# A change to a kernel

A Trainium2 kernel in raw Bass. Each change is traced through the code before it is run; then its result is given, and at the end why.

## The inputs

From the reference program:

~~~python
D_MODEL = 1024
BATCH = 1
SEQ = 128
DEPTH = 2
DEC_BATCH = 1
DEC_SEQ = 128
PAST_LEN = 128
GRID_W = 64
ROPE_BASE = 10000.0
HEAD_DIM = 64
A_HEADS = 6
A_KV_HEADS = 2
A_GROUP = A_HEADS // A_KV_HEADS
WINDOW = 128
WBLK = 128
B_HEADS = 4
NA_KH = 8
NA_KW = 16
C_HEADS = 6
C_Q_RANK = 256
C_KV_RANK = 128
C_NOPE = 64
C_ROPE = 32
C_V = 64
MIX_W = (A_HEADS + B_HEADS + C_HEADS) * HEAD_DIM
IN_WIDTHS = (A_HEADS * HEAD_DIM, A_KV_HEADS * HEAD_DIM, A_KV_HEADS * HEAD_DIM,
             B_HEADS * HEAD_DIM, B_HEADS * HEAD_DIM, B_HEADS * HEAD_DIM,
             C_Q_RANK, C_KV_RANK, C_ROPE)
IN_COLS = sum(IN_WIDTHS)
HEAD_SCALE = HEAD_DIM ** -0.5
C_SCALE = (C_NOPE + C_ROPE) ** -0.5
QBLK = 128
N_EXPERTS = 64
TOP_K = 6
MOE_GROUPS = 8
MOE_TOPK_GROUPS = 4
D_EXPERT = 256
D_SHARED = 256
ROUTED_SCALE = 2.5
MOE_BLK = 128
NEG = -1e30
EPS = 1e-6
kernel_name = "hybrid_dit_prefix_step"
~~~

The reference program's inputs, by name, type and shape:

~~~text
x_prompt: float32 [1, 128, 1024]
x_sample: float32 [1, 128, 1024]
cache_a_k: float32 [1, 2, 128, 2, 64]
cache_a_v: float32 [1, 2, 128, 2, 64]
cache_b_k: float32 [1, 2, 128, 4, 64]
cache_b_v: float32 [1, 2, 128, 4, 64]
cache_c_kv: float32 [1, 2, 128, 128]
cache_c_krope: float32 [1, 2, 128, 32]
c: float32 [1, 1024]
c_ctx: float32 [1024]
norm1_g: float32 [2, 1024]
norm2_g: float32 [2, 1024]
w_ada: float32 [2, 1024, 6144]
b_ada: float32 [2, 6144]
w_in: float32 [2, 1024, 1824]
a_sink: float32 [2, 6]
b_rpb: float32 [2, 4, 15, 31]
c_q_norm_g: float32 [2, 256]
c_w_uq: float32 [2, 256, 576]
c_kv_norm_g: float32 [2, 128]
c_w_ukv: float32 [2, 128, 768]
w_out: float32 [2, 1024, 1024]
router_w: float32 [2, 1024, 64]
router_bias: float32 [2, 64]
exp_w_gate: float32 [2, 64, 1024, 256]
exp_w_up: float32 [2, 64, 1024, 256]
exp_w_down: float32 [2, 64, 256, 1024]
sh_w_gate: float32 [2, 1024, 256]
sh_w_up: float32 [2, 1024, 256]
sh_w_down: float32 [2, 256, 1024]
final_norm_g: float32 [1024]
~~~

## The kernel

This version passes the check below. Parts that the changes do not touch are left out, as marked.

~~~python
from contextlib import ExitStack
import numpy as np
import concourse.bass as bass
from concourse import mybir
F32 = mybir.dt.float32
BF16 = mybir.dt.bfloat16
I32 = mybir.dt.int32
ALU = mybir.AluOpType
ACT = mybir.ActivationFunctionType
AX = mybir.AxisListType
P = 128
DEPTH, D, T = 2, 1024, 128
KD = D // P
NG = 2
# ... lines 15 to 21 left out
O_QA, O_KA, O_VA, O_QB, O_KB, O_VB, O_CQ, O_CKV, O_KR, IN_COLS = OFF
NZ = IN_COLS // 4
HEAD_SCALE = HD ** -0.5
C_SCALE = CD ** -0.5
# ... lines 26 to 29 left out
E, TOP_K, GROUPS, TOP_G, DE = 64, 6, 8, 4, 256
PER = E // GROUPS
ROUTED_SCALE = 2.5
XU = 32
NU = E + XU + 2
FEW = {"S": 1, "D": 2, "Q": 4}
# ... lines 36 to 39 left out
LOOP = 10
SHARED = (6, 8, 9)
PLAN = 2
# ... lines 43 to 59 left out
    for i, (kind, u) in enumerate(ORDER):
# ... lines 61 to 73 left out
    place, before, holds = [], [], {}
# ... lines 75 to 127 left out
    for kind, u in ORDER:
# ... lines 129 to 133 left out
def backbone(nc, I, consts, skew, rows, O):
    y_prompt, y_sample, new_ak, new_av, new_bk, new_bv, new_ckv, new_kr = O
    ctx = ExitStack()
    with ctx:
# ... lines 138 to 151 left out
        def sem(name):
            return ctx.enter_context(nc.semaphore(name))
        ring_buf = sb("ring", [P, NSLOT * SLOT])
        ring = ring_buf[:].rearrange("p (q w) -> p q w", q=NSLOT)
        xt = sb("xt", [P, KD, NG * T])
# ... lines 157 to 161 left out
        h2 = attn[:, 0:NG * D].rearrange("p (t d) -> p t d", t=NG)
# ... lines 163 to 167 left out
        csilu = sb("csilu", [P, KD, 32])
        ada_sb = sb("ada_sb", [P, 512])
        ctanh = sb("ctanh", [P, NG, KD])
# ... lines 171 to 173 left out
        ms = sb("ms", [P, NG])
        parts = sb("parts", [P, NG, 2])
        rs = sb("rs", [P, NG])
        rdiag = sb("rdiag", [P, NG, T])
        shr = sb("shr", [P, NG * E])
# ... lines 179 to 187 left out
        st = sb("st", [P, 4])
# ... lines 189 to 218 left out
        lg = score_view([NG, E])
        mask = shr[:].rearrange("p (t e) -> p t e", t=NG)
# ... lines 221 to 233 left out
        inr = count_view([E], XU)
# ... lines 235 to 240 left out
        key = list_view([3], E)
        kdiag = list_view([E], E)
        cmpk = list_view([E], E)
        place = list_view([2], E)
        ohr = list_view([E], E)
# ... lines 246 to 256 left out
        sa = moe_view([512])
        ysb = moe_view([D])
        sht = moe_view([2, NG * T])
        shift_rows = kt_buf[:, KEYT * KH * T - NG * D:]
        x1g = kt_buf[:, 0:KD * NG * T].rearrange("p (c n) -> p c n", c=KD)
        last_gains = heads[:, 0:D]
        root = rdiag
# ... lines 264 to 266 left out
        ps = ctx.enter_context(nc.psum_tensor("ps", [P, 8, 512], F32))
        ident = tbl[:, C_ID:C_ID + P]
        xview = ps[:, 0:4, :].rearrange("p b (c n) -> p (b c) n", c=2)
# ... lines 270 to 295 left out
        s_const = sem("s_const")
        s_x = sem("s_x")
        s_vec, s_more_vec = sem("s_vec"), sem("s_more_vec")
        s_small, s_gain, s_router = sem("s_small"), sem("s_gain"), sem("s_router")
        s_skew, s_bias = sem("s_skew"), sem("s_bias")
        s_shift = sem("s_shift")
        s_ring = [sem(f"s_ring{q}") for q in range(NSLOT)]
# ... lines 303 to 322 stand in the diff
            p = PLACE_OF[n]
            return (behind[l] * SLOT // CHUNK + p) % RCH if p < RCH else p
# ... lines 325 to 333 left out
        def down_of(c):
            return chunk(c).rearrange("p (k d) -> p k d", k=2)
# ... lines 336 to 342 left out
        def load_of(part, i, e):
            return LOADS.index((part, i, e))
# ... lines 345 to 400 left out
        def copy_set(eng, n, on_act):
            kind, i = head_sets[n]
            bank = (n + 2) % 6
            scale = 1.0
# ... lines 405 to 411 left out
            else:
                d, at = (P, i) if kind == "q" else (CD, PAIRS + i)
                scale = HEAD_SCALE if kind == "q" else C_SCALE
# ... lines 415 to 422 left out
        def _(sp):
# ... lines 424 to 469 left out
            for l in range(DEPTH):
# ... lines 471 to 522 left out
                        attention_loads(l)
                        router_loads(l)
                def load(part, e, c, there):
# ... lines 526 to 534 stand in the diff
                    for g, name in enumerate(("sh_w_gate", "sh_w_up")):
                        sp.dma_start(sh_gate_up[:, g], I[name][l].rearrange("(k p) f -> p k f", p=P)
                                     ).then_inc(s_shared, 16)
                for n in range(AHEAD):
# ... lines 539 to 544 left out
                    if p in (0, 3):
                        before = es[p // 3 - NSLOT]
                        sp.wait_ge(S["ada_mm"] if before[0] == "ada" else S["win_mm"],
# ... lines 548 to 550 left out
                    if p == 6:
                        sp.wait_ge(S["y_mm"], KD * (l + 1))
                    if p == WIDE_C:
                        sp.wait_ge(S["ssq"], 2 * l + 1)
# ... lines 555 to 561 left out
                for i, (kind, u) in enumerate(ORDER):
# ... lines 563 to 579 left out
                    if i == DOWN_LOAD:
# ... lines 581 to 583 left out
                        sp.dma_start(sh_down, I["sh_w_down"][l].rearrange("(k p) d -> p k d", p=P)).then_inc(s_shared, 16)
                    ids = []
                    waited = None
                    for part in PARTS:
                        halved = part == "down" and i == STEPS - 1
                        n = load_of(part, i, 0)
                        for e in range(FEW[kind]):
                            if BEFORE[n + e] is not None:
# ... lines 592 to 594 left out
                                    settle()
                                    waited = (part_b, step_b)
                            c = chunk_of(l, n + e)
# ... lines 598 to 609 stand in the diff
                sp.dma_start(y_prompt[0][:, h * 512:(h + 1) * 512], wide[:, 0, h * 512:(h + 1) * 512]).then_inc(s_y, 16)
                sp.wait_ge(S["fin_a"], h + 1)
                sp.dma_start(y_sample[0][:, h * 512:(h + 1) * 512], wide[:, 1, h * 512:(h + 1) * 512]).then_inc(s_y, 16)
# ... lines 613 to 615 left out
        def _(pool):
# ... lines 617 to 626 left out
            pool.memset(csilu[:], 0.0).then_inc(s_set, 1)
# ... lines 628 to 643 left out
                pool.tensor_tensor(rs[:], ms[:], mhalf[:, 0:NG], ALU.pow).then_inc(S["rs"], 1)
# ... lines 645 to 674 left out
                pool.tensor_tensor(rs[:], ms[:], mhalf[:, 0:NG], ALU.pow).then_inc(S["rs"], 1)
# ... lines 676 to 679 left out
            pool.tensor_tensor(rs[:], ms[:], mhalf[:, 0:NG], ALU.pow).then_inc(S["rs"], 1)
        @block.tensor
        def _(pe):
# ... lines 683 to 798 left out
            for l in range(DEPTH):
# ... lines 800 to 1018 left out
                for t in range(NG):
                    for c in range(KD):
                        pe.matmul(ps[:, 2 + 2 * t + c // 4, (c % 4) * P:(c % 4 + 1) * P], x1g[:, c, t * T:(t + 1) * T],
                                  ident, start=(c % 4 == 0), stop=False, is_transpose=True, skip_group_check=True)
                pe.wait_ge(s_shift, 32 * (l + 1))
                for t in range(NG):
                    pe.wait_ge(S["root"], 2 * l + t + 1)
                    for h in range(2):
                        last = pe.matmul(ps[:, 2 + 2 * t + h, :], root[:, t, :],
                                         shift_rows.rearrange("p (c g n) -> p g c n", c=KD, g=NG)[:, t, 4 * h:4 * h + 4, :],
                                         start=False, stop=True, skip_group_check=True)
                    last.then_inc(S["h2_s"], 1)
                unread(1, 1, 1)
                pe.wait_ge(S["mask"], l + 1)
                pe.matmul(ps[:, 6, 0:E], tbl[:, C_UP:C_UP + P], mask[:, 0, :], start=True, stop=True)
                pe.matmul(ps[:, 6, E:2 * E], tbl[:, C_UP:C_UP + P], mask[:, 1, :], start=True, stop=False)
                pe.matmul(ps[:, 6, E:2 * E], ones[:], mask[:, 0, :], start=False, stop=True)\
                    .then_inc(S["pos_mm"], 1)
                for i in range(NG):
# ... lines 1038 to 1050 stand in the diff
                        last = pe.transpose(ps[0:E, 6, i * T:(i + 1) * T], src, ident)
                    last.then_inc(S["exp_t"], 1)
                def slots_by_unit():
                    pe.wait_ge(S["exp_c"], l + 1)
                    for i in range(4):
                        last = pe.matmul(ps[:, 7, i * E:(i + 1) * E], by_expert[:, i * T:(i + 1) * T], ohr[:],
                                         start=True, stop=True)
                    last.then_inc(S["unit_mm"], 1)
                def shared_gate_up(t):
                    pe.wait_ge(s_shared, 48 * l + 48)
                    pe.wait_ge(S["htn"], l + 1)
# ... lines 1062 to 1075 left out
                def count_units():
                    pe.wait_ge(S["nb"], l + 1)
                    pe.matmul(ps[0:XU, 7, 128:128 + 2 * E], nbb[:, 0:XU], tbl[0:E, C_CUM:C_CUM + 2 * E],
                              start=True, stop=True).then_inc(S["cum_mm"], 1)
                def units_by_expert():
                    pe.wait_ge(S["inr"], l + 1)
                    pe.transpose(ps[0:E, 7, 0:XU], inr[:], ident[0:XU, 0:XU]).then_inc(S["one_t"], 1)
# ... lines 1083 to 1090 left out
                def gather(G):
                    pe.wait_ge(S["sel"], G + 1)
                    yield
                    for b in range(2):
                        for c in range(4 * b, 4 * b + 4):
                            for t in range(NG):
                                last = pe.matmul(ps[:, 4 + b, (c % 4) * P:(c % 4 + 1) * P],
                                                 h2[:, t, c * P:(c + 1) * P], pick[:, t, :],
                                                 start=(t == 0), stop=(t == NG - 1))
                        last.then_inc(S["ga" if b == 0 else "gb"], 1)
# ... lines 1101 to 1106 stand in the diff
                                n = load_of(part, i, e)
# ... lines 1108 to 1123 stand in the diff
                    for part, signal, b in (("gate", "gl", 6), ("up", "gu", 7)):
                        if end and b == 7:
                            add_step_before()
                            for _ in range(WARM_LAST):
                                pe.matmul(ps[:, 7, :], ident, tbl[:, 0:512], start=True, stop=True)
# ... lines 1129 to 1138 left out
                        if b == 7 and i == PLAN + 1:
                            pe.wait_ge(S["inr"], l + 1)
# ... lines 1141 to 1151 left out
                        last.then_inc(S[signal], 1)
# ... lines 1153 to 1160 left out
                    pe.wait_ge(S["sw"], G + 1)
                    pe.wait_ge(S["a"], J + 1)
                    for t in range(NG):
                        pe.transpose(ps[:, 7, t * T:(t + 1) * T], pickw[:, t, :], ident)
                    for c in range(2):
                        last = pe.transpose(ps[:, 7, 256 + c * P:256 + (c + 1) * P], act_[:, 0, c:DE:2], ident)
                    last.then_inc(S["tt"], 1)
                    if i == 0:
                        slots_by_expert()
                    if not end:
# ... lines 1171 to 1205 stand in the diff
                next(g)
                next(g)
                order_experts()
# ... lines 1209 to 1218 left out
                pe.wait_ge(S["xga"], done + (LOOP + l + 1))
                pe.wait_ge(S["xgb"], done + (LOOP + l + 1))
                pe.wait_ge(S["ya"], done + LOOP)
                pe.wait_ge(S["yb"], done + LOOP)
# ... lines 1223 to 1227 left out
            for i in range(4):
# ... lines 1229 to 1233 left out
                last.then_inc(S["x2_t"], 1)
        @block.scalar
        def _(act):
# ... lines 1237 to 1241 left out
            def squares(stream, at):
                for i in range(4):
                    act.wait_ge(stream, at + i + 1)
                    act.activation(wide[:].rearrange("p a b -> p (a b)")[:, i * 512:(i + 1) * 512],
                                   xt[:].rearrange("p a b -> p (a b)")[:, i * 512:(i + 1) * 512],
                                   ACT.Square).then_inc(S["sq"], 1)
            act.dma_start(ident, consts[:, C_ID:C_ID + P]).then_inc(s_const, 16)
            act.dma_start(vec_rows[V_C:V_C + KD, 0, :], I["c_ctx"].rearrange("(r p) -> r p", p=P)).then_inc(s_const, 16)
            act.dma_start(vec_rows[V_C + KD:V_B, 0, :], I["c"][0].rearrange("(r p) -> r p", p=P)).then_inc(s_const, 16)
            act.dma_start(vec_rows[V_B:V_N1, 0, :], I["b_ada"][0].rearrange("(r p) -> r p", p=P)).then_inc(s_vec, 16)
# ... lines 1252 to 1262 stand in the diff
            act.dma_start(tbl[:, 0:C_ID], consts[:, 0:C_ID]).then_inc(s_const, 16)
            act.dma_start(tbl[:, C_ID + P:], consts[:, C_ID + P:]).then_inc(s_const, 16)
            done = xdone = 0
            for l in range(DEPTH):
                mod = modl[:, l]
                if l:
                    squares(S["x2"], 4 * (l - 1))
                act.wait_ge(S["hn"], 2 * l + 1)
                act.wait_ge(S["mod"], 2 * l + 1)
                for c in range(4, KD):
                    for g in range(NG):
                        last = act.activation(ht[:, c, g * T:(g + 1) * T], ht[:, c, g * T:(g + 1) * T], ACT.Identity,
                                              scale=gs1[:, c, g:g + 1], bias=mod[:, c, g:g + 1])
                last.then_inc(S["ht_a"], 1)
                act.wait_ge(S["zl_mm"], l + 1)
                for t in range(NG):
                    act.activation(wide[:, t, 0:CQ], ps[:, 4 * t + 3, O_CQ - 3 * NZ:O_CKV - 3 * NZ], ACT.Square,
                                   accum_out=st[:, t:t + 1])
# ... lines 1281 to 1316 left out
                def key_copy(n):
                    act.wait_ge(S["p_t"], NSG * l + n + 1)
                    if n >= 2:
                        act.wait_ge(S["pv"], NPAIR * l + n // 2)
                    act.activation(pt[:, n % 2, :], ps[:, P_BANK[n % 2], :], ACT.Copy).then_inc(S["pt_c"], 1)
                probs(0)
                for n in range(NSG):
                    if n + 1 < NSG:
                        probs(n + 1)
                    if n == 0:
                        act.wait_ge(S["row_t"], l + 1)
                        act.activation(row16, ps[0:16, 6, 0:P], ACT.Copy)
                        for g in range(NG):
                            last = act.activation(row2[:, g * E:(g + 1) * E], ps[0:NG, 6, P:P + E], ACT.Copy,
                                                  scale=ident[0:NG, g:g + 1])
                        last.then_inc(S["row_c"], 1)
                    key_copy(n)
                for c in range(KD):
                    act.wait_ge(S["x1"], KD * l + c + 1)
                    o = (c % 4) * 256
# ... lines 1337 to 1343 stand in the diff
                act.wait_ge(s_out, 96 * (l + 1))
                for t in range(NG):
                    act.wait_ge(S["h2_s"], 2 * l + t + 1)
                    act.activation(h2[:, t, :].rearrange("p (b c a) -> p c a b", b=KD, c=KD),
                                   ps[:, 2 + 2 * t:4 + 2 * t, :].rearrange("p h (c a b) -> p (h c) a b", c=KD // 2, b=KD),
                                   ACT.Copy, scale=rs[:, t:t + 1]).then_inc(S["h2"], 1)
                def copy_second(G):
                    act.wait_ge(S["gb"], G + 1)
                    act.activation(xg[:, 4:8, :].rearrange("p a b -> p (a b)"), ps[:, 5, :], ACT.Copy)\
                        .then_inc(S["xgb"], 1)
                def step(J, G, shared=None, end=False):
                    act.wait_ge(S["gl"], J + 1)
                    if shared is not None:
                        act.wait_ge(S["sh_a"], 2 * l + shared + 1)
                    act.activation(th[:], ps[:, 6, 0:DE], ACT.Tanh, scale=0.5).then_inc(S["th"], 1)
                    act.wait_ge(S["tt"], J + 1)
                    act.activation(sa[:], ps[:, 7, :], ACT.Copy).then_inc(S["sa"], 1)
                    if not end:
                        copy_second(G + 1)
                    if shared is not None:
                        act.wait_ge(S["sh_t"], 2 * l + shared + 1)
# ... lines 1365 to 1370 stand in the diff
                def shared_tanh(t):
                    act.wait_ge(S["sh_mm"], 2 * l + t + 1)
                    act.activation(th[:], ps[:, 7, 0:DE], ACT.Tanh, scale=0.5).then_inc(S["sh_th"], 1)
# ... lines 1374 to 1389 left out
                step(done + (STEPS - 1), done + (STEPS + l), end=True)
                done = done + STEPS
            for h in range(2):
# ... lines 1393 to 1399 stand in the diff
                act.activation(wide[:, 1, h * 512:(h + 1) * 512], wide[:, 1, h * 512:(h + 1) * 512], ACT.Copy,
                               scale=rs[:, 1:2]).then_inc(S["fin_a"], 1)
        @block.vector
        def _(dve):
# ... lines 1404 to 1408 left out
            def mean_square(n, b):
                dve.wait_ge(S["ssq"], n - 1)
                dve.tensor_scalar(ms[:], ps[:, b, 0:4].rearrange("p (g c) -> p g c", g=NG)[:, :, 0], 1.0 / D, EPS,
                                  ALU.mult, ALU.add).then_inc(S["ms"], 1)
            def diagonals(n):
                dve.wait_ge(S["rs"], n)
                for g in range(NG):
                    last = dve.tensor_scalar(rdiag[:, g, :], ident, rs[:, g:g + 1], None, ALU.mult)
                last.then_inc(S["rdiag"], 1)
            def shape(chunks, gs, shift, mod):
                for c in chunks:
                    for g in range(NG):
                        last = dve.tensor_scalar(ht[:, c, g * T:(g + 1) * T], ht[:, c, g * T:(g + 1) * T],
                                                 gs[:, c, g:g + 1], mod[:, shift + c, g:g + 1], ALU.mult, ALU.add)
                return last
# ... lines 1424 to 1437 stand in the diff
            diagonals(1)
            dve.wait_ge(S["open_t"], COLS_TURNED)
            then(dve.tensor_copy(colsl[:], ps[:, 4, 0:DEPTH * P].rearrange("p (l r) -> p l r", l=DEPTH)[:, :, 0:V_ROWS]))
            dve.wait_ge(S["rs_mm"], 1)
            dve.wait_ge(S["xt_c"], 2)
            normed(0, 4, 5)
            normed(4, KD, 5).then_inc(S["hn"], 1)
            def split_modulation(h):
                dve.wait_ge(S["half_mm"], 2 * h + 2)
                dve.tensor_copy(ada_sb[:, h * 256:(h + 1) * 256], ps[:, 7, h * 256:(h + 1) * 256]).then_inc(S["half_d"], 1)
                dve.wait_ge(S["open_t"], HALVES_TURNED + h)
                for s in range(2):
                    lo = KD * s + 4 * h
# ... lines 1451 to 1455 left out
                last.then_inc(S["half_d"], 1)
                dve.wait_ge(S["half_d"], 2 * h + 2)
# ... lines 1458 to 1469 left out
                    dve.tensor_tensor(ada_sb[:], ps[:, 7, :], ada_sb[:], ALU.add).then_inc(S["ada_c"], 1)
                else:
                    dve.tensor_copy(ada_sb[:], ps[:, 7, :]).then_inc(S["ada_c"], 1)
            def ada_add(n):
                al, third = (ada_late[0] + ada_late[1])[n]
                dve.wait_ge(S["ada_t"], n + 1)
                lo = 16 * third
# ... lines 1477 to 1486 left out
            for l in range(DEPTH):
                mod, cols = modl[:, l], colsl[:, l]
# ... lines 1489 to 1498 left out
                    dve.tensor_copy(ada_sb[:], ps[:, 7, :]).then_inc(S["ada_c"], 1)
# ... lines 1500 to 1506 left out
                def move_z(t, n):
# ... lines 1508 to 1510 left out
                    lo = O_KA if n == 0 else n * NZ
# ... lines 1512 to 1611 left out
                        dve.tensor_copy(shr[:], ps[:, 6, 2 * P:3 * P]).then_inc(S["shr"], 1)
# ... lines 1613 to 1627 left out
                for c in range(KD):
# ... lines 1629 to 1634 left out
                    last.then_inc(S["x1"], 1)
                    dve.wait_ge(S["x1"], KD * l + c + 1)
# ... lines 1637 to 1639 left out
                    last.then_inc(S["x1g"], 1)
                    if 1 <= c < KD - 1:
                        dve.wait_ge(S["sq"], (KD + 4) * l + c + 1)
                        if c > 1:
                            dve.wait_ge(S["acc"], (KD - 2) * l + c - 1)
                        o = (c % 4) * 256
                        dve.tensor_tensor(wide[:, 0, 0:256], wide[:, 0, 0:256], wide[:, c // 4, o:o + 256], ALU.add)\
                            .then_inc(S["acc"], 1)
                mean_square(2 * l + 2, 0)
                dve.wait_ge(S["rs"], 2 * l + 2)
                dve.wait_ge(S["shr"], l + 1)
                dve.wait_ge(S["logit"], l + 1)
                for t in range(NG):
                    last = dve.scalar_tensor_tensor(lg[:, t, :], ps[:, 1, t * E:(t + 1) * E], rs[:, t:t + 1],
# ... lines 1654 to 1660 stand in the diff
                    for g in range(GROUPS):
                        last = dve.max(top8[:, t, g, :], selv[:, t, g * PER:(g + 1) * PER])
                then(last)
# ... lines 1664 to 1683 left out
                dve.tensor_scalar(mask[:], repl[:], 2.0 * NEG, None, ALU.is_lt).then_inc(S["mask"], 1)
# ... lines 1685 to 1708 left out
                def weigh(kind, u, G):
                    few, w = FEW[kind], SLOTS[kind]
                    at = wu[:, :, bass.ds(u, few)] if not isinstance(u, int) else wu[:, :, u:u + few]
                    dve.wait_ge(S["sel"], G + 1)
# ... lines 1713 to 1719 left out
                                             ALU.mult, ALU.mult)
                then(last)
                dve.wait_ge(S["cnt_mm"], l + 1)
# ... lines 1723 to 1744 stand in the diff
                then(dve.tensor_scalar(cnt[:], tbl[0:E, C_OVER:C_OVER + 4], cap_e[:, 1:2], None, ALU.is_lt))
                then(dve.tensor_reduce(key[:, 1:2], cnt[:], AX.X, ALU.add))
                dve.tensor_scalar(nbb[:], ones[0:E, :], key[:, 1:2], None, ALU.mult).then_inc(S["nb"], 1)
                def slots_by_expert():
                    dve.wait_ge(S["exp_t"], l + 1)
                    dve.tensor_copy(by_expert[:], ps[0:E, 6, :]).then_inc(S["exp_c"], 1)
                def slots_by_unit():
                    dve.wait_ge(S["unit_mm"], l + 1)
# ... lines 1753 to 1755 left out
                    dve.wait_ge(S["exp_c"], l + 1)
                    dve.tensor_scalar(beyond[:], by_expert[:, 0:2 * T], cap_e[:, 0:1], None, ALU.subtract)
                    dve.wait_ge(S["units"], l + 1)
                def count_units():
                    dve.wait_ge(S["cum_mm"], l + 1)
# ... lines 1761 to 1772 left out
                    dve.tensor_scalar(diag[:, XU:2 * XU], ident[0:XU, 0:XU], uv[:, 3:4], None, ALU.mult)\
                        .then_inc(S["inr"], 1)
# ... lines 1775 to 1782 left out
                def slots_beyond():
# ... lines 1784 to 1786 left out
                        dve.tensor_tensor(posu[:, t, E:E + XU], ps[:, 7, 256 + t * XU:256 + (t + 1) * XU],
                                          urow[:, 0:XU], ALU.subtract)
                        dve.tensor_copy(wu[:, t, E:E + XU], ps[:, 7, 256 + (2 + t) * XU:256 + (3 + t) * XU])
# ... lines 1790 to 1795 stand in the diff
                        dve.wait_ge(S["sw"], G + 1)
                        choose(kind, u)
                    dve.wait_ge(S["th"], J + 1)
                    dve.scalar_tensor_tensor(a1[:], th[:], 1.0, ps[:, 6, 0:DE], ALU.add, ALU.mult).then_inc(S["cval"], 1)
                    dve.wait_ge(S["cval"], J + 1)
                    dve.wait_ge(S["gu"], J + 1)
                    dve.tensor_tensor(act_[:, 0, :], a1[:], ps[:, 7, 0:DE], ALU.mult).then_inc(S["a"], 1)
                    if kind is not None:
                        copy_first(G + 1)
                    dve.wait_ge(S["tt"], J + 1)
                    if kind is not None:
                        weigh(kind, u, G + 1)
# ... lines 1808 to 1813 stand in the diff
                    if i == PLAN:
                        count_units()
                    if i == PLAN + 1:
                        units_by_expert()
                    if i == PLAN + 2:
                        slots_beyond()
                        diagonals(2 * l + 2)
                    if i == SHARED[0] - 1:
                        dve.wait_ge(S["rs_mm"], 2 * l + 2)
# ... lines 1823 to 1825 left out
                        shape(range(KD), gs2, 24, mod).then_inc(S["htn"], 1)
# ... lines 1827 to 1834 left out
                G = done + (LOOP + l + 1)
                dve.wait_ge(S["gb"], G)
                dve.wait_ge(S["sw"], G)
                choose(*ORDER[LOOP])
                weigh(*ORDER[LOOP], G)
                copy_first(G)
                for i in range(LOOP, STEPS - 1):
# ... lines 1842 to 1866 stand in the diff
            dve.wait_ge(S["rs"], 2 * DEPTH + 1)
            dve.wait_ge(S["x2g"], 4)
            for h in range(2):
                dve.tensor_scalar(wide[:, 0, h * 512:(h + 1) * 512], wide[:, 0, h * 512:(h + 1) * 512], rs[:, 0:1], None,
                                  ALU.mult).then_inc(S["x2g"], 1)
_INS = ["x_prompt", "x_sample", "cache_a_k", "cache_a_v", "cache_b_k", "cache_b_v", "cache_c_kv", "cache_c_krope",
        "c", "c_ctx", "norm1_g", "norm2_g", "w_ada", "b_ada", "w_in", "a_sink", "b_rpb", "c_q_norm_g", "c_w_uq",
        "c_kv_norm_g", "c_w_ukv", "w_out", "router_w", "router_bias", "exp_w_gate", "exp_w_up", "exp_w_down",
# ... lines 1875 to 1894 left out
~~~

## The check

Each version is built for the chip and then run in the instruction-level simulator with its race detector on. The run must end, and the outputs must be finite and agree with the reference within bounds. A version can fail by a data race, a semaphore race, a deadlock, NaN or inf, wrong values, a read of memory that it has not written, or a refusal by the build. The simulator fills memory that was never written with NaN and refuses most reads of bytes that still belong to an earlier tile.

## Change 1, to the kernel above

~~~diff
--- before.py
+++ after.py
@@ -303,20 +303,21 @@
         s_chunk = [sem(f"s_chunk{c}") for c in range(NCH + ONCE)]
         s_open = {ent: s_chunk[j] for j, ent in enumerate(opening)}
         s_xload = {part: sem(f"s_x_{part}") for part in PARTS}
-        s_shared, s_last = sem("s_shared"), sem("s_last")
+        s_shared = sem("s_shared")
+        s_last = [sem("s_last_half"), sem("s_last_third_quarter")]
         s_out, s_y = sem("s_out"), sem("s_y")
         s_sp = sem("s_sp")
         s_set = sem("s_set")
         s_dve, s_act = sem("s_dve"), sem("s_act")
-        names = ("open_t", "xt_c", "ctanh", "csilu", "half_mm", "half_d", "first_sq", "ada_mm", "ada_c", "ada_t", "ada_add", "win_mm", "mod", "sq", "ssq", "ms", "zl_mm", "rs", "rdiag", "rs_mm",
+        names = ("open_t", "xt_c", "tanh", "csilu", "half_mm", "half_d", "ada_mm", "ada_c", "ada_t", "ada_add", "win_mm", "mod", "sq", "ssq", "ms", "zl_mm", "rs", "rdiag", "rs_mm",
                  "hn", "ht_d", "ht_a", "z_mm", "z_d", "z_a", "stat_d", "stat_a", "stat_r", "lat_d", "kcq_t",
                  "kcq_c", "qkv_mm", "qc_c", "v_mm", "v_c", "kn_mm", "kn_c", "rope", "qk_t", "qk_d", "qk_a", "s_mm", "nmax", "prob", "norm", "p_t", "pt_c",
-                 "pv", "ot_d", "y_mm", "x1", "x1g", "root", "h2_s", "h2", "acc", "row_t", "row_c", "shr_mm", "shr", "logit", "lg", "rtanh",
-                 "mask", "pos_mm", "cnt_mm", "key", "key_mm", "ohr", "exp_t", "exp_c", "xid_mm", "unit_mm", "nb", "cum_mm", "inr",
+                 "pv", "ot_d", "y_mm", "x1", "x1g", "root", "h2_s", "h2", "acc", "row_t", "row_c", "shr_mm", "shr", "logit", "lg",
+                 "mask", "pos_mm", "cnt_mm", "listed", "list_mm", "exp_t", "exp_c", "unit_mm", "nb", "cum_mm", "inr",
                  "one_t", "oneh", "ext_mm", "plan", "more", "units", "sh_mm",
                  "sh_th", "sh_a", "sh_t", "sht_c", "sel", "sw", "ga", "gb", "xga", "xgb", "gl", "gu", "th", "a",
-                 "tt", "sa", "y0", "y1", "ya", "yb", "added", "x2",
-                 "htn", "x2_t", "x2_sq", "x2g", "fin_a", "cval")
+                 "tt", "sa", "y0", "y1", "ya", "yb", "y_third", "yc", "yd", "added", "x2",
+                 "htn", "x2_t", "sq_t", "x2g", "fin_a", "cval")
         S = {n: sem("s_" + n) for n in names}
         block = ctx.enter_context(nc.Block())
         def chunk_of(l, n):
@@ -526,9 +527,9 @@
                     sp.dma_start(chunk(c),
                                  I["exp_w_" + part][l, e, :, :].rearrange("(p k) n -> p (k n)", p=P)
                                  ).then_inc(there, 16)
-                def load_half(e, c, h, there):
-                    sp.dma_start(down_of(c)[:, :, h * 512:(h + 1) * 512],
-                                 I["exp_w_down"][l, e, :, h * 512:(h + 1) * 512].rearrange("(p k) n -> p k n", p=P)
+                def load_columns(e, c, lo, hi, there):
+                    sp.dma_start(down_of(c)[:, :, lo:hi],
+                                 I["exp_w_down"][l, e, :, lo:hi].rearrange("(p k) n -> p k n", p=P)
                                  ).then_inc(there, 16)
                 def attention_done():
                     sp.wait_ge(S["pv"], NPAIR * (l + 1))
@@ -598,12 +599,14 @@
                             if part == "gate":
                                 ids.append(sp.value_load(xexp[0:1, u + e:u + e + 1], min_val=0, max_val=E - 1))
                             if halved:
-                                load_half(ids[e], c, 0, s_last)
+                                load_columns(ids[e], c, 0, 512, s_last[0])
                             else:
                                 load(part, ids[e], c, s_chunk[c])
                         if halved:
                             for e in range(FEW[kind]):
-                                load_half(ids[e], chunk_of(l, n + e), 1, s_chunk[chunk_of(l, n + e)])
+                                load_columns(ids[e], chunk_of(l, n + e), 512, 768, s_last[1])
+                            for e in range(FEW[kind]):
+                                load_columns(ids[e], chunk_of(l, n + e), 768, 1024, s_chunk[chunk_of(l, n + e)])
                 done = done + STEPS
             for h in range(2):
                 sp.wait_ge(S["x2g"], 4 + h + 1)
@@ -1038,13 +1041,13 @@
                     last = pe.matmul(ps[0:E, 7, 0:2], mask[:, i, :], ones[:, 0:2], start=(i == 0), stop=(i == 1))
                 last.then_inc(S["cnt_mm"], 1)
                 def order_experts():
-                    pe.wait_ge(S["key"], l + 1)
+                    pe.wait_ge(S["listed"], 2 * l + 1)
                     pe.matmul(ps[0:E, 7, 64:128], ones[0:E, 0:E], kdiag[:], start=True, stop=True)\
-                        .then_inc(S["key_mm"], 1)
+                        .then_inc(S["list_mm"], 1)
                 def list_experts():
-                    pe.wait_ge(S["ohr"], l + 1)
+                    pe.wait_ge(S["listed"], 2 * l + 2)
                     pe.matmul(ps[0:1, 7, 128:128 + E], tbl[0:E, C_PART:C_PART + 1], ohr[:], start=True, stop=True)\
-                        .then_inc(S["xid_mm"], 1)
+                        .then_inc(S["list_mm"], 1)
                 def slots_by_expert():
                     for i in range(4):
                         src = (pos1 if i < 2 else we)[:, i % 2, :]
@@ -1101,6 +1104,7 @@
                         yield
                 def step(J, G, kind, i, extra=None, end=False):
                     w = SLOTS[kind]
+                    end_adds = False
                     def wait_for(part):
                         if extra is None:
                             for e in range(FEW[kind]):
@@ -1108,16 +1112,25 @@
                                 pe.wait_ge(s_chunk[chunk_of(l, n)], landed(l, n))
                         else:
                             pe.wait_ge(s_xload[part], (extra + 1) * 32)
-                    def add(b, of, signal=False):
-                        pe.wait_ge(S["ya" if b == 0 else "yb"], of)
-                        for c in range(4 * b, 4 * b + 4):
+                    def add(c0, c1):
+                        for c in range(c0, c1):
                             last = pe.matmul(xview[:, c, :], ysb[:, c * P:(c + 1) * P], sa[:, 0:NG * T],
                                              start=(i == 1 and c % 2 == 0), stop=True, skip_group_check=True)
-                            if signal and c % 2 == 1:
+                            if end_adds and c % 2 == 1:
                                 last.then_inc(S["added"], 1)
                     def add_step_before():
-                        add(0, J)
-                        add(1, J)
+                        pe.wait_ge(S["ya"], J)
+                        add(0, 4)
+                        pe.wait_ge(S["yb"], J)
+                        add(4, 8)
+                    def down_columns(b, lo, hi):
+                        for k in range(2):
+                            for e in range(FEW[kind]):
+                                last = pe.matmul(ps[w * e:w * (e + 1), b, 0:hi - lo],
+                                                 sa[:, 256 + k * P + w * e:256 + k * P + w * (e + 1)],
+                                                 down_of(chunk_of(l, load_of("down", i, e)))[:, k, lo:hi],
+                                                 start=(k == 0), stop=(k == 1))
+                        return last
                     pe.wait_ge(S["xga"], G + 1)
                     if i:
                         pe.wait_ge(S["xgb"], G + 1)
@@ -1171,35 +1184,39 @@
                         next(g)
                     pe.wait_ge(S["sa"], J + 1)
                     if end:
-                        pe.wait_ge(s_last, 16 * FEW[kind] * (l + 1))
-                    else:
+                        end_adds = True
+                        pe.wait_ge(s_last[0], 16 * FEW[kind] * (l + 1))
+                        down_columns(4, 0, 256)
+                        down_columns(5, 256, 512).then_inc(S["y0"], 1)
+                        pe.wait_ge(S["ya"], J + 1)
+                        add(0, 2)
+                        pe.wait_ge(S["yb"], J + 1)
+                        add(2, 4)
+                        pe.wait_ge(s_last[1], 16 * FEW[kind] * (l + 1))
+                        down_columns(6, 512, 768).then_inc(S["y_third"], 1)
                         wait_for("down")
+                        down_columns(7, 768, 1024).then_inc(S["y1"], 1)
+                        pe.wait_ge(S["yc"], l + 1)
+                        add(4, 6)
+                        pe.wait_ge(S["yd"], l + 1)
+                        add(6, 8)
+                        return
+                    wait_for("down")
                     for b in range(2):
-                        if not end:
-                            pe.wait_ge(S["xga" if b == 0 else "xgb"], G + 2)
-                        if end and b == 1:
-                            wait_for("down")
-                        for k in range(2):
-                            for e in range(FEW[kind]):
-                                last = pe.matmul(ps[w * e:w * (e + 1), 4 + b, :],
-                                                 sa[:, 256 + k * P + w * e:256 + k * P + w * (e + 1)],
-                                                 down_of(chunk_of(l, load_of("down", i, e)))[:, k, b * 512:(b + 1) * 512],
-                                                 start=(k == 0), stop=(k == 1))
-                        last.then_inc(S["y0" if b == 0 else "y1"], 1)
-                        if b == 0 and i == 0:
+                        pe.wait_ge(S["xga" if b == 0 else "xgb"], G + 2)
+                        down_columns(4 + b, b * 512, (b + 1) * 512).then_inc(S["y0" if b == 0 else "y1"], 1)
+                        if b == 1 and i == 0:
                             slots_by_unit()
-                        if b == 0 and i == PLAN:
+                        if b == 1 and i == PLAN:
                             count_units()
-                        if b == 0 and i == PLAN + 1:
+                        if b == 1 and i == PLAN + 1:
                             units_by_expert()
-                        if b == 0 and i == PLAN + 2:
+                        if b == 1 and i == PLAN + 2:
                             slots_beyond()
                         if b == 0 and i == SHARED[0] - 1:
                             spread(2 * l + 2, 7)
                         if b == 0 and i in SHARED[0:2]:
                             shared_by_feature()
-                        if end:
-                            add(b, J + 1, signal=True)
                 unread(1, 1, 3)
                 pe.wait_ge(S["h2"], 2 * l + 2)
                 g = gather(done + l)
@@ -1252,11 +1269,11 @@
             act.dma_start(vec_rows[V_N1:V_N2, 0, :], I["norm1_g"][0].rearrange("(r p) -> r p", p=P)).then_inc(s_vec, 16)
             act.wait_ge(S["open_t"], VEC_TURNED)
             act.activation(ctanh[:].rearrange("p a b -> p (a b)"), ps[:, 6, 0:V_B], ACT.Tanh,
-                           scale=0.5).then_inc(S["ctanh"], 1)
+                           scale=0.5).then_inc(S["tanh"], 1)
             act.wait_ge(s_x, 32)
             for t in range(NG):
                 act.activation(ht[:].rearrange("p a b -> p (a b)")[:, t * D:(t + 1) * D], wide[:, t, :], ACT.Square,
-                               accum_out=st[:, t:t + 1]).then_inc(S["first_sq"], 1)
+                               accum_out=st[:, t:t + 1]).then_inc(S["sq_t"], 1)
             act.wait_ge(S["open_t"], X_TURNED + 1)
             act.activation(xt[:, 4:8, :], xview[:, 4:8, :], ACT.Copy).then_inc(S["xt_c"], 1)
             act.wait_ge(S["half_mm"], 3)
@@ -1337,7 +1354,7 @@
                     act.activation(wide[:, c // 4, o:o + 256], xt[:, c, :], ACT.Square).then_inc(S["sq"], 1)
                 act.wait_ge(S["lg"], 2 * l + 1)
                 act.activation(score[:].rearrange("p a b -> p (a b)"), lg[:].rearrange("p a b -> p (a b)"), ACT.Tanh,
-                               scale=0.5).then_inc(S["rtanh"], 1)
+                               scale=0.5).then_inc(S["tanh"], 1)
                 act.wait_ge(S["lg"], 2 * l + 2)
                 for t in range(NG):
                     act.activation(root[:, t, :], ident, ACT.Copy, scale=root_c[:, t:t + 1]).then_inc(S["root"], 1)
@@ -1365,6 +1382,12 @@
                         act.activation(sht[:, :, shared * T:(shared + 1) * T],
                                        ps[:, 7, 0:2 * T].rearrange("p (c n) -> p c n", c=2), ACT.Copy)\
                             .then_inc(S["sht_c"], 1)
+                    if end:
+                        act.wait_ge(S["y0"], J + 1)
+                        act.activation(ysb[:, 256:512], ps[:, 5, 0:256], ACT.Copy).then_inc(S["yb"], 1)
+                        act.wait_ge(S["y_third"], l + 1)
+                        act.activation(ysb[:, 512:768], ps[:, 6, 0:256], ACT.Copy).then_inc(S["yc"], 1)
+                        return
                     act.wait_ge(S["y1"], J + 1)
                     act.activation(ysb[:, 512:1024], ps[:, 5, :], ACT.Copy).then_inc(S["yb"], 1)
                 copy_second(done + l)
@@ -1393,7 +1416,7 @@
                 act.wait_ge(S["x2_t"], 2 * h + 2)
                 for t in range(NG):
                     act.activation(ht[:, 4 * h + 2 * t:4 * h + 2 * t + 2, :].rearrange("p a b -> p (a b)"),
-                                   ps[:, 4 + 2 * t + h, :], ACT.Square, accum_out=parts[:, t, h:h + 1])                        .then_inc(S["x2_sq"], 1)
+                                   ps[:, 4 + 2 * t + h, :], ACT.Square, accum_out=parts[:, t, h:h + 1])                        .then_inc(S["sq_t"], 1)
             act.wait_ge(S["rs"], 2 * DEPTH + 1)
             for h in range(2):
                 act.wait_ge(S["x2g"], 2 * h + 2)
@@ -1424,14 +1447,14 @@
             def normed(c0, c1, b):
                 rsb = ps[:, b, 256:512].unsqueeze(1).to_broadcast([P, c1 - c0, NG * T])
                 return dve.tensor_tensor(ht[:, c0:c1, :], xt[:, c0:c1, :], rsb, ALU.mult)
-            dve.wait_ge(S["ctanh"], 1)
+            dve.wait_ge(S["tanh"], 1)
             dve.wait_ge(s_set, 5)
             then(dve.scalar_tensor_tensor(ctanh[:].rearrange("p a b -> p (a b)"),
                                           ctanh[:].rearrange("p a b -> p (a b)"), 1.0,
                                           ps[:, 6, 0:V_B], ALU.add, ALU.mult))
             dve.tensor_scalar(csilu[:, :, 0:NG].rearrange("p k g -> p g k"), ctanh[:], 0.5, None, ALU.mult)\
                 .then_inc(S["csilu"], 1)
-            dve.wait_ge(S["first_sq"], 2)
+            dve.wait_ge(S["sq_t"], 2)
             dve.tensor_scalar(ms[:], st[:, 0:NG], 1.0 / D, EPS, ALU.mult, ALU.add).then_inc(S["ms"], 1)
             dve.wait_ge(S["open_t"], X_TURNED)
             dve.tensor_copy(xt[:, 0:4, :], xview[:, 0:4, :]).then_inc(S["xt_c"], 1)
@@ -1654,7 +1677,7 @@
                                                     shr[:, t * E:(t + 1) * E], ALU.mult, ALU.add)
                 last.then_inc(S["lg"], 1)
                 dve.tensor_tensor(root_c[:], ms[:], rs[:], ALU.mult).then_inc(S["lg"], 1)
-                dve.wait_ge(S["rtanh"], l + 1)
+                dve.wait_ge(S["tanh"], l + 2)
                 then(dve.tensor_scalar(score[:], score[:], 0.5, 0.5, ALU.mult, ALU.add))
                 then(dve.tensor_tensor(selv[:], score[:], rbias[:].unsqueeze(1).to_broadcast([P, NG, E]), ALU.add))
                 for t in range(NG):
@@ -1723,22 +1746,22 @@
                 dve.tensor_copy(key[:, 2:3], ps[0:E, 7, 0:1])
                 then(dve.tensor_scalar(key[:, 0:1], ps[0:E, 7, 0:1], float(E), tbl[0:E, C_KEY:C_KEY + 1],
                                        ALU.mult, ALU.add))
-                dve.tensor_scalar(kdiag[:], ident[0:E, 0:E], key[:, 0:1], None, ALU.mult).then_inc(S["key"], 1)
+                dve.tensor_scalar(kdiag[:], ident[0:E, 0:E], key[:, 0:1], None, ALU.mult).then_inc(S["listed"], 1)
                 dve.tensor_copy(wu[:, :, 0:STATIC], we[:, :, 0:STATIC])
-                dve.wait_ge(S["key_mm"], l + 1)
+                dve.wait_ge(S["list_mm"], 2 * l + 1)
                 then(dve.tensor_scalar(cmpk[:], ps[0:E, 7, 64:128], key[:, 0:1], None, ALU.is_gt))
                 then(dve.tensor_reduce(place[:, 0:1], cmpk[:], AX.X, ALU.add))
                 then(dve.tensor_scalar(place[:, 1:2], place[:, 0:1], 1.0, None, ALU.add))
                 dve.tensor_scalar(ohr[:], tbl[0:E, C_PLACE:C_PLACE + E], place[:, 1:2], None, ALU.is_equal)\
-                    .then_inc(S["ohr"], 1)
+                    .then_inc(S["listed"], 1)
                 def copy_first(G):
                     dve.wait_ge(S["ga"], G + 1)
                     dve.tensor_copy(xg[:, 0:4, :].rearrange("p a b -> p (a b)"), ps[:, 4, :]).then_inc(S["xga"], 1)
                 copy_first(done + l)
-                dve.wait_ge(S["xid_mm"], l + 1)
+                dve.wait_ge(S["list_mm"], 2 * l + 2)
                 dve.tensor_copy(xexp[:, 0:E], ps[0:1, 7, 128:128 + E]).then_inc(S["plan"], 1)
                 weigh(*ORDER[0], done + l)
-                dve.wait_ge(S["ohr"], l + 1)
+                dve.wait_ge(S["listed"], 2 * l + 2)
                 then(dve.tensor_tensor(cmpk[:], ohr[:], tbl[0:E, C_CAP:C_CAP + E], ALU.mult))
                 then(dve.tensor_reduce(cap_e[:, 0:1], cmpk[:], AX.X, ALU.add))
                 then(dve.tensor_tensor(cap_e[:, 1:2], key[:, 2:3], cap_e[:, 0:1], ALU.subtract))
@@ -1790,6 +1813,16 @@
                     dve.memset(posu[:, :, E + XU:NU], 0.0)
                     dve.memset(wu[:, :, E + XU:NU], 0.0)
                     dve.tensor_copy(xexp[:, E:E + XU], urow[0:1, XU:2 * XU]).then_inc(S["more"], 1)
+                def add_result(chunks):
+                    for c in chunks:
+                        if c % 2 == 0:
+                            dve.wait_ge(S["added"], 4 * l + c // 2 + 1)
+                        for g in range(NG):
+                            last = dve.scalar_tensor_tensor(xt[:, c, g * T:(g + 1) * T], xview[:, c, g * T:(g + 1) * T],
+                                                            mod[:, 40 + c, g:g + 1], xt[:, c, g * T:(g + 1) * T],
+                                                            ALU.mult, ALU.add)
+                        if c % 2 == 1:
+                            last.then_inc(S["x2"], 1)
                 def step(J, G, i, kind=None, u=None):
                     if kind is not None:
                         dve.wait_ge(S["gb"], G + 1)
@@ -1808,6 +1841,13 @@
                     if i == 0:
                         slots_by_expert()
                     dve.wait_ge(S["y0"], J + 1)
+                    if kind is None:
+                        dve.tensor_copy(ysb[:, 0:256], ps[:, 4, 0:256]).then_inc(S["ya"], 1)
+                        add_result(range(4))
+                        dve.wait_ge(S["y1"], J + 1)
+                        dve.tensor_copy(ysb[:, 768:1024], ps[:, 7, 0:256]).then_inc(S["yd"], 1)
+                        add_result(range(4, KD))
+                        return
                     dve.tensor_copy(ysb[:, 0:512], ps[:, 4, :]).then_inc(S["ya"], 1)
                     if i == 0:
                         slots_by_unit()
@@ -1842,25 +1882,16 @@
                     step(done + i, done + (i + l + 1), i, *ORDER[i + 1])
                 step(done + (STEPS - 1), done + (STEPS + l), STEPS - 1)
                 done = done + STEPS
-                for c in range(KD):
-                    if c % 2 == 0:
-                        dve.wait_ge(S["added"], 4 * l + c // 2 + 1)
-                    for g in range(NG):
-                        last = dve.scalar_tensor_tensor(xt[:, c, g * T:(g + 1) * T], xview[:, c, g * T:(g + 1) * T],
-                                                        mod[:, 40 + c, g:g + 1], xt[:, c, g * T:(g + 1) * T],
-                                                        ALU.mult, ALU.add)
-                    if c % 2 == 1:
-                        last.then_inc(S["x2"], 1)
                 dve.wait_ge(S["x2"], 4 * l + 4)
             dve.wait_ge(s_more_vec, 16 * 7)
             def last_gain(t, h):
-                dve.wait_ge(S["x2_sq"], 2 * h + t + 1)
+                dve.wait_ge(S["sq_t"], NG + 2 * h + t + 1)
                 dve.tensor_tensor(wide[:, t, h * 512:(h + 1) * 512], ps[:, 4 + 2 * t + h, :],
                                   last_gains[:, h * 512:(h + 1) * 512], ALU.mult).then_inc(S["x2g"], 1)
             last_gain(0, 0)
             last_gain(1, 0)
             last_gain(0, 1)
-            dve.wait_ge(S["x2_sq"], 4)
+            dve.wait_ge(S["sq_t"], NG + 4)
             then(dve.tensor_reduce(ms[:], parts[:], AX.X, ALU.add))
             dve.tensor_scalar(ms[:], ms[:], 1.0 / D, EPS, ALU.mult, ALU.add).then_inc(S["ms"], 1)
             last_gain(1, 1)
~~~

### Trace

**Step 1, the hunks.**
- Semaphores: `s_last` becomes two. `ctanh`/`rtanh` merge into `tanh`, `first_sq`/`x2_sq` into `sq_t`, `key`/`ohr` into `listed`, `key_mm`/`xid_mm` into `list_mm`. `y_third`, `yc`, `yd` are new.
- SP: `load_columns`; the last down load splits into 0:512 (`s_last[0]`), 512:768 (`s_last[1]`), 768:1024 (`s_chunk`).
- PE: `order_experts` and `list_experts` use the merged names.
- PE `step`: `add(c0, c1)`, `end_adds`, `down_columns`.
- PE end path writes banks 4, 5, 6, 7 over 256 columns. `slots_by_unit`, `count_units`, `units_by_expert`, `slots_beyond` move from `b == 0` to `b == 1`.
- ACT: three renamed increments; the end path copies banks 5 and 6 to `ysb[:, 256:768]`.
- DVE: renamed waits; `add_result` moves into the last step; bank 4 goes to `ysb[:, 0:256]`, bank 7 to `ysb[:, 768:1024]`.

**Step 2, semaphore count.** Four merges remove four, `s_last` adds one, and three names are new. The total is unchanged.

**Step 3, merged counts.**
- `tanh`: the opening gives 1, layer 0 gives 2, layer 1 gives 3. The waits are 1 and `l + 2`. The layer-0 increment needs `lg`, which DVE produces after its wait for 1.
- `sq_t`: the opening gives 2, the tail gives 3 to 6. `NG + 2*h + t + 1` is 3, 4, 5, 6 for (t,h) = (0,0), (1,0), (0,1), (1,1), which is ACT's loop order with h outer. `NG + 4` is 6.
- `listed`: kdiag gives 2l+1, ohr gives 2l+2, both from DVE. The ohr write follows the wait `list_mm >= 2l+1`, which follows PE's wait for 2l+1.
- `list_mm`: 2l+1 from the bank 7 write at 64:128, 2l+2 from the write at 128:192. Each has one producer engine and matching waits.

**Step 4, DMA semaphores.** Can a wait on `s_last[0]` or `s_last[1]` be met early? Each receives `FEW[kind]` DMAs of 16 per layer, and PE waits for `16 * FEW[kind] * (l + 1)`, the full total, so every DMA must have landed. Each `s_chunk` still gets one DMA per expert, so `landed` keeps its meaning. The three column ranges of `down_of(c)` are disjoint, and all follow the same `BEFORE` waits, since the two later loops come after the first on SP.

**Step 5, `end_adds`.** `add` reads `end_adds` through a closure, and `step` assigns it. `add_step_before` runs in the gate/up loop while it is False. The four end calls cover c = 0-1, 2-3, 4-5, 6-7 and each increments `added` once at the odd c. That makes 4 per layer, matching `4 * l + c // 2 + 1`.

**Step 6, end path, banks 4 and 5.** Are earlier readers done when `down_columns(4, 0, 256)` and `down_columns(5, 256, 512)` write? `add_step_before` waited `ya >= J` and `yb >= J`, the evacuations of step J-1. The gather copies were covered by the `xga` and `xgb` waits for `G + 1`. `y0` rides on the last bank 5 matmul. The Trainium skill, "PSUM — Partial Sum Buffer", states that matmuls start and complete in program order, so `y0 >= J+1` covers bank 4 too. DVE then reads bank 4 and ACT reads bank 5, which are different banks. Within a bank each expert e writes partitions `w*e:w*(e+1)` with `start=(k == 0)`; the partition split and flags are those of the removed loop, with narrower columns.

**Step 7, end path, banks 6 and 7.** Bank 6 was read by ACT's tanh (`th`) and DVE's `a1` (`cval`). DVE waits `th` and `cval` before the multiply that increments `a`, and PE waited `a >= J+1` before its transposes. Bank 7 was read by that multiply and by ACT's copy into `sa`; PE waits `sa >= J+1` before the end path. ACT reads bank 6 after `y_third >= l+1` while PE writes bank 7. DVE reads bank 7 after `y1 >= J+1`. Both banks are clear of overlap.

**Step 8, `ysb` and `xview`.** Do the new `ysb` writes overtake PE's reads of step J-1? Those reads are in `add_step_before`, ahead of the `y0` matmul, and every writer waits `y0`, `y_third` or `y1`. Reads: c 0-1 need 0:256 (`ya`), c 2-3 need 256:512 (`yb`), c 4-5 need 512:768 (`yc`), c 6-7 need 768:1024 (`yd`), each waited. `ya`, `yb`, `y0`, `y1` still rise once per step. `xview[:, c]` lies in bank c // 2. DVE reads bank 0 after `added` 4l+1 while PE adds to bank 1, and each bank is read only after its own increment.

**Step 9, cycle in the end path?** DVE order: `ya`, wait added 1, wait added 2, wait `y1`, `yd`, added 3, added 4. Added 2 needs `yb`, which needs only `y0`. `y1` needs only DMAs. Added 3 needs `yc` from `y_third`. Added 4 needs `yd`, issued before DVE waits for added 3. The chain runs through.

**Step 10, the moved planning calls.** They now follow `xgb >= G+2` and the `y1` matmuls. Does this form a cycle? `copy_second(G + 1)` waits only on `gb` and comes before ACT's `y1` wait. At i = 0, DVE issues `slots_by_expert` (`exp_c`), waits `y0`, issues `ya`, then waits `unit_mm`; PE's `slots_by_unit` needs only `exp_c`. At PLAN, DVE waits `cum_mm` after `ya`, and PE produces it after `y1` without needing anything later from DVE. At PLAN+1, `inr` was produced in step PLAN. Do the bank 7 writes race? They still follow `sa >= J+1`, and ACT reads bank 5 meanwhile. The guards between DVE's reads of bank 7 and the next step's "up" write are unchanged; only the one for `inr` is printed, the rest of that loop is left out. The PE body of `slots_beyond` is also left out.

**Step 11, moved `add_result` and leftover readers.** It keeps its waits, and `dve.wait_ge(S["x2"], 4*l + 4)` follows. The removed block took no other wait with it. Do the next layer's writes to banks 6 and 7 overtake the new reads? PE waited `yc` and `yd`, which those reads increment, before leaving the step. The operands are fp32 PSUM reads by ACT and DVE into SBUF, one PSUM input each, and the matmul outputs fit a bank.

**Step 12, forecast.** No fault follows from the printed lines. The riskiest new access is `down_columns(7, 768, 1024)` overwriting bank 7, closed by `pe.wait_ge(S["sa"], J + 1)` and the earlier wait on `a`. The remaining risk is a race on bank 7 from the later planning calls, whose guards lie partly in omitted lines. The version should pass.

Verdict before the run: it passes the check (chance of passing: 82 in 100).

### Result

The version passed the check.

## Why change 1 passed

A near version failed with a data race:

~~~text
PsumBankConflict: PSUM bank conflict (core 0): Activation READ(ps) and the earlier DVE READ(ps) both use PSUM bank 4, partitions 0-31, and nothing orders them: the earlier instruction is DVE instruction #423 and engine Activation is only synchronized with DVE instructions through #422.
Prior Instruction I-10668 : DVE TensorCopy wait:S[s_y0]>=R[DVE_tmp_10635] out=[dt.float32@kt_buf_set+3072:[[4608, 128], [1, 256]]] in=[dt.float32@ps_set+2048:[[4096, 128], [1, 256]]]  update:S[s_ya]++1
[cut]
~~~

From that version to this one (the hunks that bear on the fault; 5 others are left out):

~~~diff
--- before.py
+++ after.py
@@ -1127,7 +1127,7 @@
                         for k in range(2):
                             for e in range(FEW[kind]):
-                                last = pe.matmul(ps[w * e:w * (e + 1), 4 + b, lo:hi],
+                                last = pe.matmul(ps[w * e:w * (e + 1), b, 0:hi - lo],
                                                  sa[:, 256 + k * P + w * e:256 + k * P + w * (e + 1)],
-                                                 down_of(chunk_of(l, load_of("down", i, e)))[:, k, b * 512 + lo:b * 512 + hi],
+                                                 down_of(chunk_of(l, load_of("down", i, e)))[:, k, lo:hi],
                                                  start=(k == 0), stop=(k == 1))
                         return last
@@ -1187,5 +1187,6 @@
                         end_adds = True
                         pe.wait_ge(s_last[0], 16 * FEW[kind] * (l + 1))
-                        down_columns(0, 0, 512).then_inc(S["y0"], 1)
+                        down_columns(4, 0, 256)
+                        down_columns(5, 256, 512).then_inc(S["y0"], 1)
                         pe.wait_ge(S["ya"], J + 1)
                         add(0, 2)
@@ -1384,7 +1385,7 @@
                     if end:
                         act.wait_ge(S["y0"], J + 1)
-                        act.activation(ysb[:, 256:512], ps[:, 4, 256:512], ACT.Copy).then_inc(S["yb"], 1)
+                        act.activation(ysb[:, 256:512], ps[:, 5, 0:256], ACT.Copy).then_inc(S["yb"], 1)
                         act.wait_ge(S["y_third"], l + 1)
-                        act.activation(ysb[:, 512:768], ps[:, 5, 0:256], ACT.Copy).then_inc(S["yc"], 1)
+                        act.activation(ysb[:, 512:768], ps[:, 6, 0:256], ACT.Copy).then_inc(S["yc"], 1)
                         return
                     act.wait_ge(S["y1"], J + 1)
~~~

The weak place is the last step's evacuation, where DVE and ACT are both released by `y0` and nothing orders one against the other. The deciding rule is in the Trainium skill, "PSUM — Partial Sum Buffer": two engines may not use one bank × quadrant at once, reads and disjoint columns included; the chip raises `PSUM_COLLISION`. The message agrees.

The near version wrote `down_columns(0, 0, 512)` into bank 4 alone. The DVE copy in its message, I-10668, waits on `s_y0`, reads 256 columns at `ps_set+2048` (4 × 512) and increments `s_ya`: this is `ysb[:, 0:256], ps[:, 4, 0:256]`. The printed message gives the Activation read only as a read of bank 4; the diff shows that read as `ps[:, 4, 256:512]`, whose last wait is `act.wait_ge(S["y0"], J + 1)`.

This version lets `down_columns` name the bank and issues `down_columns(4, 0, 256)` and `down_columns(5, 256, 512)`. DVE reads bank 4 and ACT reads `ps[:, 5, 0:256]`, so no order between them is needed. The original kernel was protected the same way, with DVE on bank 4 and ACT on bank 5. One `y0` increment covers both banks because that page states that matmuls complete in program order. A run on the chip: not run.

The trace in hindsight. Step 6 decided it: "DVE then reads bank 4 and ACT reads bank 5, which are different banks." Step 12 ranked the bank 7 overwrite as riskiest, while the near run failed on the pair closed in step 6.

Step 1 is false in "three renamed increments": ACT has four, `tanh` twice and `sq_t` twice. Step 9 is false in "`y1` needs only DMAs": PE first waits for `ya` and `yb` at `J + 1`; DVE issues `ya` before it waits on `y1`, so no cycle forms.

Steps 4 (`landed`, the `BEFORE` waits) and 10 (bank 7 guards, `slots_beyond`) rested on left-out lines; the pass settles those doubts for the simulator only.

To carry over. When a PSUM evacuation is split between DVE and ACT and both wait on the same matmul semaphore, write down the bank each one reads. Disjoint columns of one bank × quadrant still collide unless a wait orders the two engines.
